# A change to a kernel

A Trainium2 kernel in raw Bass. Each change is traced through the code before it is run; then its result is given, and at the end why.

## The inputs

From the reference program:

~~~python
D_MODEL = 1024
BATCH = 1
SEQ = 256
DEPTH = 1
DEC_BATCH = 8
DEC_SEQ = 4
PAST_LEN = 2048
PAGE_SIZE = 128
POOL_WINDOWS = (2, 4, 8, 16)
POOL_GROUPS = len(POOL_WINDOWS)
POOL_GROUP_DIM = 128
POOL_DIM = POOL_GROUPS * POOL_GROUP_DIM
POOL_BUF = max(POOL_WINDOWS) - 1
N_HEADS = 8
HEAD_DK = 128
HEAD_DV = 128
QK_DIM = N_HEADS * HEAD_DK
V_DIM = N_HEADS * HEAD_DV
CONV_WIDTH = 4
CONV_DIM = 2 * QK_DIM + V_DIM
DELTA_CHUNK = 64
N_GROUPS = 4
EXPERTS_PER_GROUP = 8
N_EXPERTS = N_GROUPS * EXPERTS_PER_GROUP
TOP_K = 2
D_EXPERT = 256
IN_DIM = POOL_DIM + CONV_DIM + 2 * N_HEADS + V_DIM + 2 * D_MODEL
SPLITS = [int(s) for s in np.cumsum([POOL_DIM, CONV_DIM, N_HEADS, N_HEADS, V_DIM, D_MODEL])]
EPS = 1e-6
kernel_name = 'hybrid_pool_gdn_hmoe_step'
_drawn_inputs = setup_inputs
def setup_inputs(seed: int = 0) -> dict:
    key = jax.random.key(seed)
    ks = jax.random.split(key, 28)
    f32 = jnp.float32
    L = DEPTH
    def nrm(k, shape, scale):
        return jax.random.normal(k, shape, f32) * scale
    dt = jax.random.uniform(ks[11], (L, N_HEADS), f32, 0.001, 0.1)
    return {
        'x_prompt': nrm(ks[0], (BATCH, SEQ, D_MODEL), 1.0),
        'x_sample': nrm(ks[1], (DEC_BATCH, DEC_SEQ, D_MODEL), 1.0),
        'cache_pool': nrm(ks[2], (L, DEC_BATCH, POOL_BUF, POOL_DIM), 1.0),
        'cache_conv': nrm(ks[3], (L, DEC_BATCH, CONV_WIDTH - 1, CONV_DIM), 1.0),
        'state_delta': nrm(ks[4], (L, DEC_BATCH, N_HEADS, HEAD_DK, HEAD_DV), 0.3),
        'norm1_w': 1.0 + nrm(ks[5], (L, D_MODEL), 0.02),
        'w_in': nrm(ks[6], (L, D_MODEL, IN_DIM), D_MODEL ** -0.5),
        'w_pool': nrm(ks[7], (L, POOL_GROUPS, POOL_GROUP_DIM, POOL_GROUP_DIM), POOL_GROUP_DIM ** -0.5),
        'pool_scale': 1.0 + nrm(ks[8], (L, POOL_DIM), 0.1),
        'w_conv': nrm(ks[9], (L, CONV_WIDTH, CONV_DIM), CONV_WIDTH ** -0.5),
        'a_log': jnp.log(jax.random.uniform(ks[10], (L, N_HEADS), f32, 1.0, 16.0)),
        'dt_bias': jnp.log(jnp.expm1(dt)),
        'o_norm_w': 1.0 + nrm(ks[12], (L, HEAD_DV), 0.02),
        'w_branch_pool': nrm(ks[13], (L, POOL_DIM, D_MODEL), POOL_DIM ** -0.5),
        'w_branch_delta': nrm(ks[14], (L, V_DIM, D_MODEL), V_DIM ** -0.5),
        'w_out': nrm(ks[15], (L, D_MODEL, D_MODEL), D_MODEL ** -0.5),
        'norm2_w': 1.0 + nrm(ks[16], (L, D_MODEL), 0.02),
        'w_router_group': nrm(ks[17], (L, D_MODEL, N_GROUPS), D_MODEL ** -0.5),
        'b_router_group': nrm(ks[18], (L, N_GROUPS), 0.01),
        'w_router_expert': nrm(ks[19], (L, D_MODEL, N_GROUPS, EXPERTS_PER_GROUP), D_MODEL ** -0.5),
        'b_router_expert': nrm(ks[20], (L, N_GROUPS, EXPERTS_PER_GROUP), 0.01),
        'w_gate': nrm(ks[21], (L, N_EXPERTS, D_MODEL, D_EXPERT), D_MODEL ** -0.5),
        'w_up': nrm(ks[22], (L, N_EXPERTS, D_MODEL, D_EXPERT), D_MODEL ** -0.5),
        'w_down': nrm(ks[23], (L, N_EXPERTS, D_EXPERT, D_MODEL), D_EXPERT ** -0.5),
        'final_norm_w': 1.0 + nrm(ks[24], (D_MODEL,), 0.02),
    }
def setup_inputs(seed=0):
    import zlib
    import numpy as np
    out = dict(_drawn_inputs(seed))
    spreads = {}
    factors = {'b_router_expert': 5.374, 'final_norm_w': 2.856}
    for name, (base, spread) in spreads.items():
        noise = np.random.default_rng([zlib.crc32(name.encode()), seed]).standard_normal(out[name].shape)
        drawn = base * np.exp(spread * noise) if base else spread * noise
        out[name] = __import__('jax').numpy.asarray(drawn.astype(out[name].dtype))
    for name, factor in factors.items():
        out[name] = (out[name] * factor).astype(out[name].dtype)
    return out
~~~

## The kernel

This version passes the check below. Parts that the changes do not touch are left out, as marked.

~~~python
from contextlib import ExitStack
import concourse.bass as bass
from concourse import mybir
F32 = mybir.dt.float32
I32 = mybir.dt.int32
U32 = mybir.dt.uint32
ALU = mybir.AluOpType
ACT = mybir.ActivationFunctionType
AX = mybir.AxisListType
P = 128
D = 1024
KD = D // P
TP = 256
BD, TD = 8, 4
TS = BD * TD
T = TP + TS
TILES = [P, P, TS]
NT = len(TILES)
H = 8
DK = 128
NG = 4
PBUF = 15
CW = 4
NQKV = 3 * H
# ... lines 25 to 36 left out
SLOT = 8 * 256
RA = 6
PROJ = ([QKV_C + P * c for c in range(NQKV)] + [POOL_C + P * g for g in range(NG)]
        + [Z_C + P * h for h in range(H)] + [GATE_C + P * m for m in range(2 * KD)])
N_V, N_POOL, N_Z, N_GATE, N_PROJ = 2 * H, NQKV, NQKV + NG, NQKV + NG + H, len(PROJ)
IN_ITEMS = N_PROJ // 2
BP_ITEMS, BD_ITEMS, WO_ITEMS = 2, 4, 4
A_ITEMS = IN_ITEMS + BP_ITEMS + BD_ITEMS + WO_ITEMS
ARENA = 50560
CE = CW - 1 + TP
EW = CE + BD * (CW - 1 + TD)
PE0 = PBUF + TP
EPW = PE0 + BD * (PBUF + TD)
NACC = EW - (CW - 1)
RAWC = CE - (CW - 1)
# ... lines 52 to 57 stand in the diff
                norm2_w, w_router_group, b_router_group, w_router_expert, b_router_expert, w_gate,
                w_up, w_down, final_norm_w, y_prompt, y_sample, new_pool_prompt, new_conv_prompt,
                new_delta_prompt, new_pool_sample, new_conv_sample, new_delta_sample):
    x_rows = [x_prompt[0, 0:P, :], x_prompt[0, P:TP, :], x_sample.rearrange("b t d -> (b t) d")]
    y_rows = [y_prompt[0, 0:P, :], y_prompt[0, P:TP, :], y_sample.rearrange("b t d -> (b t) d")]
# ... lines 63 to 69 left out
    with ExitStack() as ctx:
# ... lines 71 to 74 left out
        ps = [ctx.enter_context(nc.psum_tensor(f"ps{i}", [P, 512], F32)) for i in range(8)]
# ... lines 76 to 79 left out
            def take(self, n, parts=P):
                self.at += n
                assert self.at <= ARENA, self.at
                return arena[0:parts, self.at - n:self.at]
        slots = [arena[:, SLOT * i:SLOT * (i + 1)] for i in range(2 * RA)]
        low = Cut(RA * SLOT)
        AT = low.take(2 * H * P).rearrange("p (g i) -> p g i", i=P)
        X = low.take(2 * H * P).rearrange("p (g i) -> p g i", i=P)
        XT = low.take(2 * H * P).rearrange("p (g i) -> p g i", i=P)
        aqT = low.take(2 * H * P).rearrange("p (g i) -> p g i", i=P)
        Sd = low.take(2 * BD * P).rearrange("p (u b v) -> p u b v", u=2, b=BD)
        rows_d = low.take(4 * H * TS).rearrange("p (r h i) -> p r h i", r=4, h=H)
        rbd_room = low.take(4 * H * TS)
        rbd = rbd_room[0:TS, :].rearrange("p (r h i) -> p r h i", r=4, h=H)
        assert low.at <= 2 * RA * SLOT
        conv_raw = arena[0:BD * (CW - 1), RA * SLOT:RA * SLOT + NQKV * P]
        pool_raw = arena[0:BD * PBUF, RA * SLOT + NQKV * P:RA * SLOT + NQKV * P + NG * P]
        pooled = Sd.rearrange("p u b v -> p (u b v)")[:, 0:NG * T].rearrange("p (g t) -> p g t", g=NG)
        dec = Cut(RA * SLOT)
# ... lines 99 to 105 stand in the diff
        hT = high.take(KD * T).rearrange("p (k t) -> p k t", k=KD)
        merged = hT
        qkvT = high.take(NQKV * T).rearrange("p (c t) -> p c t", c=NQKV)
        zT = high.take(H * T).rearrange("p (c t) -> p c t", c=H)
        gT = high.take(2 * KD * T).rearrange("p (c t) -> p c t", c=2 * KD)
        xt = gT.rearrange("p c t -> p (c t)")[:, 0:NT * D].rearrange("p (n d) -> p n d", n=NT)
        work0 = high.at
        E = [high.take(EW) for _ in range(3)]
        EP = [high.take(EPW) for _ in range(2)]
# ... lines 115 to 120 left out
        oTok = stage.rearrange("p (n d) -> p n d", n=NT)
        ypT = high.take(NG * T).rearrange("p (g t) -> p g t", g=NG)
# ... lines 123 to 135 left out
        wab = rb_room[:, P + NG * P:P + NG * P + KD * 2 * H].rearrange("p (k n) -> p k n", k=KD)
# ... lines 137 to 139 left out
        prod = wk.take(256)
        egd = wk.take(H * TS).rearrange("p (h i) -> p h i", h=H)
        tmpd = wk.take(H * TS).rearrange("p (h i) -> p h i", h=H)
        Dd = wk.take(H * TS).rearrange("p (h i) -> p h i", h=H)
        Nd = wk.take(H * TS).rearrange("p (h i) -> p h i", h=H)
# ... lines 145 to 151 stand in the diff
        Y = [RB[:, 0, :], RB[:, 1, :]]
        rbf = RB.rearrange("p r t -> p (r t)")
# ... lines 154 to 160 stand in the diff
            n = 1
            for d in dims:
                n *= d
            v = sc[:, scat[0]:scat[0] + n]
# ... lines 165 to 175 left out
        brk, nber, kds, eGl = scal(NT, H), scal(NT, H), scal(NT, H), scal(NT, H)
        eGd = scal(H, BD)
        oss, orr = scal(NT, H), scal(NT, H)
# ... lines 179 to 181 left out
        bmask, invc = sb_small[:, 24:24 + BD], sb_small[:, 32:48]
# ... lines 183 to 214 left out
        get = sb("get", [P, TBL], I32)
        idc = sb("idc", [P, 4], I32)
        ecst = sb("ecst", [P, 2, NE])
        more_i = sb("more_i", [P, 1], I32)
# ... lines 219 to 225 stand in the diff
            for d in dims:
                n *= d
            v = r[:, :, rcat[0]:rcat[0] + n]
            rcat[0] += n
# ... lines 230 to 242 left out
        S = Sems()
        ring_in = [sem(f"ring_in{i}") for i in range(2 * RA)]
# ... lines 245 to 254 left out
        free = [0] * N_PROJ
# ... lines 256 to 259 left out
        def _(sp):
            for n in range(NT):
                sp.dma_start(xt[0:TILES[n], n, :], x_rows[n]).then_inc(S["x_in"], 16)
            sp.dma_start(wab, w_in[0, :, AB_C:Z_C].rearrange("(k p) n -> p k n", p=P)).then_inc(S["misc_in"], 16)
            for i in range(A_ITEMS):
# ... lines 265 to 267 left out
                to = slots[i % RA]
                if i < IN_ITEMS:
                    c = PROJ[2 * i]
                    src = w_in[0, :, c:c + 256].rearrange("(k p) n -> p k n", p=P)
                elif i < IN_ITEMS + BP_ITEMS:
                    c = 512 * (i - IN_ITEMS)
                    src = w_branch_pool[0, :, c:c + 512].rearrange("(k p) n -> p k n", p=P)
                else:
# ... lines 276 to 278 left out
                    src = w[0, :, c:c + 256].rearrange("(k p) n -> p k n", p=P)
                sp.dma_start(to.rearrange("p (k n) -> p k n", n=src.shape[2]), src).then_inc(ring_in[i % RA], 16)
            def expert_weights(i, u, w):
                for j, (t, ex) in enumerate([(w_gate, 0), (w_up, 0), (w_gate, 1), (w_up, 1), (w_down, 0), (w_down, 1)]):
                    if isinstance(i, int):
                        src = t[0, w + ex]
# ... lines 285 to 290 left out
                    else:
                        src = t[0, bass.ds(w + ex, 1)].rearrange("e a b -> (e a) b")
# ... lines 293 to 297 left out
                    sp.dma_start(slots[RA * u + j].rearrange("p (a n) -> p a n", a=a),
                                 src.rearrange("(p a) n -> p a n", a=a)).then_inc(ring_in[RA * u + j], 16)
# ... lines 300 to 307 left out
        def _(pool):
            chain = [0]
            def link(ins):
                chain[0] += 1
                ins.then_inc(S["pool_chain"], 1)
                pool.wait_ge(S["pool_chain"], chain[0])
# ... lines 314 to 421 left out
            def column(table, p, to, n):
                src = table[:, p:p + 1] if isinstance(p, int) else table[:, bass.ds(p, 1)]
# ... lines 424 to 454 left out
        def _(act):
            chain = [0]
            def link(ins):
                chain[0] += 1
                ins.then_inc(S["act_chain"], 1)
                act.wait_ge(S["act_chain"], chain[0])
# ... lines 461 to 476 left out
            def load_state(h, again):
                act.dma_start(Sd[:, h % 2], state_delta[0, :, h].rearrange("b k v -> k b v")).then_inc(
                    S[f"s{'2' if again else ''}_in{h % 2}"], 16)
            act.wait_ge(S["x_in"], 16 * NT)
            act.wait_ge(S["sc_one"], 1)
            for n, m in enumerate(TILES):
                nc.scalar.activation(hT.rearrange("p k t -> p (k t)")[0:m, 0:D], xt[0:m, n, :], ACT.Square,
                                     accum_out=ss1[0:m, n:n + 1]).then_inc(S["sq_sum"], 1)
# ... lines 485 to 493 left out
            def evac(n):
                act.wait_ge(S["proj"], n + 1)
                src = ps[n % 2]
                if n < NQKV:
# ... lines 498 to 502 left out
                    dst, at, lead, w = E[n % 3], CW - 1, CE, CW - 1
                elif n < N_Z:
# ... lines 505 to 508 left out
                    dst, at, lead, w = EP[g % 2], PBUF, PE0, PBUF
# ... lines 510 to 518 left out
                else:
                    nc.scalar.activation(gT[:, n - N_GATE, :], src[:, 0:T], ACT.Tanh, scale=0.5).then_inc(S["proj_free"], 1)
            def silu(n):
                act.wait_ge(S["conv"], n + 1)
                nc.scalar.activation(qkvT[:, n, 0:TP], C[n % 2][:, 0:TP], ACT.Silu).then_inc(S["silu"], 1)
# ... lines 524 to 526 left out
                nc.scalar.activation(qkvT[:, n, T - TD:T], C[n % 2][:, NACC - TD:NACC], ACT.Silu).then_inc(S["silu"], 1)
                if n < N_V:
# ... lines 529 to 531 left out
                    nc.scalar.activation(SQ[n % 2], qkvT[:, n, :], ACT.Square).then_inc(S["sqd"], 1)
            def raw_rows(j):
                act.wait_ge(S["raw_t"], 4 * j + 4)
                nc.scalar.activation(stage[0:RAWN, 512 * j:512 * j + 512], ps[2 + j % 2][0:RAWN, :],
                                     ACT.Copy).then_inc(S["raw_ev"], 1)
            for n in range(NQKV):
# ... lines 538 to 540 left out
                if n == 3:
                    act.wait_ge(S["g_scal"], 1)
                    nc.scalar.activation(t1, Gc, ACT.Exp).then_inc(S["g_exp"], 1)
                    nc.scalar.activation(kds, kds, ACT.Exp).then_inc(S["g_exp"], 1)
# ... lines 545 to 555 left out
            for b_ in range(BD):
                at = CW - 1 + 7 * b_ + TD
                act.dma_start(new_conv_sample[0, b_], stage[at:at + CW - 1, :]).then_inc(S["stage_out"], 16)
            def rows_exp(h):
                act.wait_ge(S["dt"], 2 * h + 2)
                nc.scalar.activation(egq, ps[3][:, P:TP], ACT.Exp).then_inc(S["expd"], 1)
# ... lines 562 to 568 left out
            act.wait_ge(S["stage_out"], 16 * (1 + BD))
            act.wait_ge(S["newp_t"], NG)
            nc.scalar.activation(stage[0:PBUF, 0:512], ps[2][0:PBUF, :], ACT.Copy).then_inc(S["newp_ev"], 1)
            nc.scalar.activation(stage[0:TS, 512:1024], ps[6][0:TS, :], ACT.Copy).then_inc(S["newp_ev"], 1)
            act.wait_ge(S["newp_ev"], 2)
            act.dma_start(new_pool_prompt[0, 0], stage[0:PBUF, 0:512]).then_inc(S["newo"], 16)
            for b_ in range(BD):
                act.dma_start(new_pool_sample[0, b_, PBUF - TD:PBUF, :],
                              stage[TD * b_:TD * b_ + TD, 512:1024]).then_inc(S["newo"], 16)
# ... lines 578 to 584 left out
            nc.scalar.activation(rows_f[:, 0:512], ps[3][:, :], ACT.Copy).then_inc(S["dec_act"], 1)
            nc.scalar.activation(rows_f[:, 512:1024], ps[4][:, :], ACT.Copy).then_inc(S["dec_act"], 1)
            act.wait_ge(S["dec_act"], 1)
            nc.scalar.activation(egd, rows_d[:, 0], ACT.Exp).then_inc(S["dec_act"], 1)
            act.wait_ge(S["decdve"], 1)
# ... lines 590 to 594 left out
            for j in range(4):
                act.wait_ge(S["xt_pe"], j + 1)
                nc.scalar.activation(XT[:, 4 * j:4 * j + 4, :].rearrange("p g i -> p (g i)"), ps[2 + j][:, :],
                                     ACT.Copy).then_inc(S["xt_ev"], 1)
            for n in range(3 * H):
                if n in GATE_AT:
                    evac(GATE_AT[n])
                act.wait_ge(S["y_pe"], n + 1)
# ... lines 603 to 647 stand in the diff
                act.wait_ge(S["sdn_dve"], 2 * h + 2)
                act.dma_start(new_delta_sample[0, :, h].rearrange("b k v -> k b v"), Sd[:, h % 2]).then_inc(S["sd_out"], 16)
                if h + 2 < H:
                    act.wait_ge(S["sd_out"], 16 * (h + 1))
                    load_state(h + 2, True)
            act.wait_ge(S["y_done"], 6)
            for n, m in enumerate(TILES):
                act.dma_start(xr[0:m, n, :], x_rows[n]).then_inc(S["xr_in"], 16)
            act.wait_ge(S["bd_dve"], KD)
# ... lines 657 to 659 left out
            for n, m in enumerate(TILES):
                nc.scalar.activation(xg[n % 2][0:m, :], x2[0:m, n, :], ACT.Square,
                                     accum_out=ss1[0:m, n:n + 1]).then_inc(S["sq_sum"], 1)
# ... lines 663 to 668 left out
            for j in range(2):
                for t, m in enumerate(TILES):
                    act.wait_ge(S["h2_t"], NT * j + t + 1)
                    nc.scalar.activation(h2T[:, 4 * j:4 * j + 4, P * t:P * t + m],
                                         ps[NT * j + t][:, 0:4 * m].rearrange("p (k t) -> p k t", k=4),
                                         ACT.Copy).then_inc(S["h2_ev"], 1)
# ... lines 675 to 682 left out
            def results(q, v, cnt):
                act.wait_ge(S["m_dn"], q + 1)
                wait_from(S[f"dn_out{v}"], cnt * 16)
                nc.scalar.activation(dn[v][:, 0:512], ps[5][:, :], ACT.Copy).then_inc(S["m_dnA"], 1)
            def act_rows(q, v):
                act.wait_ge(S["m_aT"], q + 1)
                nc.scalar.activation(actT[v].rearrange("p c t -> p (c t)"), ps[4][:, 0:FE], ACT.Copy).then_inc(S["m_aTev"], 1)
            def pair(i, u):
# ... lines 691 to 693 left out
                nc.scalar.activation(xgT[u][:, 4:8, :].rearrange("p k t -> p (k t)"), ps[1][:, :],
                                     ACT.Copy).then_inc(S["m_TevA"], 1)
# ... lines 696 to 715 left out
            for n, m in enumerate(TILES):
                act.wait_ge(S["fin_sum"], n + 1)
                nc.scalar.activation(xg[n % 2][0:m, :], x2[0:m, n, :], ACT.Square,
                                     accum_out=ss1[0:m, n:n + 1]).then_inc(S["sq_sum"], 1)
# ... lines 720 to 727 left out
            act.wait_ge(S["out_dma"], 32)
        @block.tensor
        def _(pe):
            mm = nc.tensor.matmul
            def flip(out, in_, m):
                return nc.tensor.transpose(out, in_, ident[0:m, 0:m])
# ... lines 734 to 761 left out
            def proj(n):
                item = n // 2
# ... lines 764 to 772 left out
            def squares(n):
# ... lines 774 to 801 left out
            def new_pool(g):
                pe.wait_ge(S["proj_free"], free[N_POOL + g])
# ... lines 804 to 807 left out
                flip(ps[6][0:TS, g * P:(g + 1) * P], C[g % 2][:, 0:TS], P).then_inc(S["newp_t"], 1)
            def pool_mix(g):
# ... lines 810 to 814 left out
                mm(ps[7][:, 0:T], wpool[:, g, :], pooled[:, g, :], start=True, stop=True).then_inc(S["wp_pe"], 1)
# ... lines 816 to 822 left out
            def prep(h):
# ... lines 824 to 828 left out
                mm(ps[4][:, 0:TP], ones, RB[:, 2, :], start=True, stop=True).then_inc(S["rows"], 1)
# ... lines 830 to 848 left out
            for n in range(N_GATE, N_GATE + LEAD_GATES):
                proj(n)
                if n == N_GATE + 1:
                    pe.wait_ge(S["decdve"], 3)
# ... lines 853 to 860 left out
                if n == N_GATE + 3:
                    pe.wait_ge(S["dinv_dve"], 3)
                    for h in range(H):
                        last = mm(ps[6][0:TS, TS * h:TS * h + TS], IAd[0:TS, h, :], N2d[0:TS, h, :], start=True, stop=True)
                    last.then_inc(S["dinv_pe"], 1)
            pe.wait_ge(S["diag"], 16 * 17 + 16 * 8)
            pe.wait_ge(S["newp_ev"], 2)
            pe.wait_ge(S["decdve"], 3)
            pe.wait_ge(S["dec_act"], 2)
            for j in range(4):
# ... lines 871 to 876 stand in the diff
                if n == 0:
                    pe.wait_ge(S["xt_ev"], 4)
                if n >= 2:
                    pe.wait_ge(S["y_ev"], n - 1)
                if n >= H:
                    pe.wait_ge(S["merge"], n - H + 1)
                for c in range(2):
                    last = mm(ps[2 + n % 2][:, P * c:P * c + P], am[n % 2][:, P * c:P * c + P], X[:, 2 * h + c, :],
                              start=True, stop=True)
                last.then_inc(S["y_pe"], 1)
            def merge_x(n):
# ... lines 888 to 891 left out
                for c in range(2):
                    if L < 2:
                        mm(ps[4 + n % 2][:, P * c:P * c + P], XT[:, 2 * h + c, :], Y[n % 2][:, P * c:P * c + P],
                           start=True, stop=True)
                    last = mm(ps[4 + n % 2][:, TP + P * c:TP + P * c + P], Y[n % 2][:, P * c:P * c + P],
                              XT[:, 2 * h + c, :], start=True, stop=True)
                last.then_inc(S["xx_pe"], 1)
            for n in range(3 * H + 1):
                if n in GATE_AT:
                    proj(GATE_AT[n])
                if n < 3 * H:
# ... lines 903 to 908 stand in the diff
                    pe.wait_ge(S["kd_done"], n - 1)
                bank = ps[2 + n % 2]
                flip(bank[:, 0:P], qkvT[:, 2 * H + h, P * c:P * c + P], P)
                last = flip(bank[:, P:2 * P], qkvT[:, H + h, P * c:P * c + P], P)
                if c == 1:
                    pe.wait_ge(S["s_ev"], h + 1)
                    last = mm(bank[:, 2 * P:3 * P], qkvT[:, H + h, P:TP], St[:, h, :], start=True, stop=True)
                last.then_inc(S["vt_pe"], 1)
            def scan_b(n):
                c, h = divmod(n, H)
# ... lines 919 to 925 stand in the diff
                pe.wait_ge(S["kd_done"], n + 1)
                if n >= 2:
# ... lines 928 to 948 stand in the diff
                if 1 <= n < 2 * H + 1:
# ... lines 950 to 1011 stand in the diff
                if d % 2 == 0:
                    ring_wait(item)
                if d >= 2:
                    pe.wait_ge(S["bd_dve"], d - 1)
                w = slots[item % RA].rearrange("p (k n) -> p k n", k=KD)
                for k in range(KD):
# ... lines 1018 to 1023 stand in the diff
                ring_wait(item)
                w = slots[item % RA].rearrange("p (k n) -> p k n", k=KD)
                for t, m in enumerate(TILES):
# ... lines 1027 to 1029 left out
                    for k in range(KD):
                        last = mm(ps[4 + n % 2][0:m, 0:256], merged[:, k, P * t:P * t + m], w[:, k, :],
# ... lines 1032 to 1059 left out
            def loaded(u, j, i):
                base = -(-(A_ITEMS - j) // RA) if u == 0 else 0
                pe.wait_ge(ring_in[RA * u + j], (i + 1 + base) * 16)
# ... lines 1063 to 1118 left out
        def _(dve):
            V = nc.vector
            chain = [0]
            def link(ins):
                chain[0] += 1
                ins.then_inc(S["dve_chain"], 1)
                dve.wait_ge(S["dve_chain"], chain[0])
# ... lines 1126 to 1128 left out
            def spread(v, m, n):
                return v.unsqueeze(2).to_broadcast([m, v.shape[1], n])
# ... lines 1131 to 1220 left out
            def window(g):
# ... lines 1222 to 1225 left out
                src, w = e, 1
                for L in range(g + 1):
                    dst = wa[L % 2]
                    link(V.tensor_tensor(dst[:, 2 * w - 1:EPW], src[:, 2 * w - 1:EPW], src[:, w - 1:EPW - w], ALU.add))
                    src, w = dst, 2 * w
# ... lines 1231 to 1280 left out
            V.tensor_scalar(Dd[0:TS], Dd[0:TS], 0.0, None, ALU.min).then_inc(S["decdve"], 1)
# ... lines 1282 to 1292 left out
            V.tensor_tensor(rows_d[:, 1], rows_d[:, 1], egd, ALU.mult).then_inc(S["decdve"], 1)
            V.tensor_tensor(Nd[0:TS], Nd[0:TS], S4[:, :].unsqueeze(1).to_broadcast([TS, H, TS]), ALU.mult).then_inc(S["decdve"], 1)
# ... lines 1295 to 1308 left out
            dve.wait_ge(S["decdve"], 3)
# ... lines 1310 to 1318 left out
            V.tensor_tensor(TTd, Nd[0:TS], d_bank(6), ALU.add).then_inc(S["dinv_dve"], 1)
            def mask_level(n):
# ... lines 1321 to 1323 left out
                V.tensor_tensor(am[n % 2].rearrange("p (c t) -> p c t", c=2), AT[:, 2 * h:2 * h + 2, :],
                                lvl[L].unsqueeze(1).to_broadcast([P, 2, P]), ALU.mult).then_inc(S["atm"], 1)
# ... lines 1326 to 1344 left out
            def scan_r(n):
# ... lines 1346 to 1348 left out
                if n >= 2:
                    dve.wait_ge(S["vn_pe"], n - 1)
                    dve.wait_ge(S["s_pe"], n - 1)
                ins = V.tensor_scalar(R[n % 2], bank[:, 0:P], beta[:, c, h:h + 1], None, ALU.mult)
                if c == 1:
                    link(ins)
                    ins = V.scalar_tensor_tensor(R[n % 2], bank[:, 2 * P:3 * P], nber[:, c, h:h + 1], R[n % 2],
                                                 ALU.mult, ALU.add)
                ins.then_inc(S["R_done"], 1)
                V.tensor_scalar(kd[n % 2], bank[:, P:2 * P], kds[:, c, h:h + 1], None, ALU.mult).then_inc(S["kd_done"], 1)
            def scan_s(n):
                c, h = divmod(n, H)
                dve.wait_ge(S["s_pe"], n + 1)
                if c == 0:
                    ins = V.tensor_copy(St[:, h, :], ps[0][:, 0:P])
                else:
# ... lines 1365 to 1421 stand in the diff
                m = TILES[t]
                dve.wait_ge(S["wo_pe"], n + 1)
                cols = slice(256 * j, 256 * j + 256)
                V.scalar_tensor_tensor(x2[0:m, t, cols], ps[4 + n % 2][0:m, 0:256], 0.5, xr[0:m, t, cols],
                                       ALU.mult, ALU.add).then_inc(S["wo_dve"], 1)
            dve.wait_ge(S["sq_sum"], NT + NT)
            V.tensor_scalar(rs1, ss1, 1.0 / D, EPS, ALU.mult, ALU.add).then_inc(S["mean_sq"], 1)
# ... lines 1429 to 1446 left out
            V.tensor_tensor(eg4, lg[:, :, 0:NGR], mx8[:, :, 0:1].to_broadcast([P, NT, NGR]), ALU.subtract).then_inc(S["rt_d"], 1)
# ... lines 1448 to 1457 left out
            V.tensor_tensor(ed, mx8[:, :, 1:2], mx8[:, :, 0:1], ALU.subtract).then_inc(S["rt_d"], 1)
# ... lines 1459 to 1463 left out
            V.tensor_tensor(picks, oh[0], oh[1], ALU.add).then_inc(S["rt_d"], 1)
# ... lines 1465 to 1488 left out
            V.tensor_scalar(more_i[:, :], itf, float(PAIRS // 2), -float(PAIRS // 2), ALU.mult, ALU.add).then_inc(S["route"], 1)
# ... lines 1490 to 1553 left out
~~~

## The check

Each version is built for the chip and then run in the instruction-level simulator with its race detector on. The run must end, and the outputs must be finite and agree with the reference within bounds. A version can fail by a data race, a semaphore race, a deadlock, NaN or inf, wrong values, a read of memory that it has not written, or a refusal by the build. The simulator fills memory that was never written with NaN and refuses most reads of bytes that still belong to an earlier tile.

## Change 1, to the kernel above

~~~diff
--- before.py
+++ after.py
@@ -52,6 +52,9 @@
 RAWN = EW - RAWC
 LEAD_GATES = 6
 GATE_AT = {2 * j: N_GATE + LEAD_GATES + j for j in range(2 * KD - LEAD_GATES)}
+STATE_AT = {2 * h + 2: h for h in range(H)}
+BP_AT = {2 * d + 2: d for d in range(KD)}
+KDD_AT, RTD_AT, VND_AT, OD_AT, ODT_AT = 1, 3, 5, 7, 9
 PEEL = 2
 def hybrid_step(nc, x_prompt, x_sample, cache_pool, cache_conv, state_delta, norm1_w, w_in, w_pool,
                 pool_scale, w_conv, a_log, dt_bias, o_norm_w, w_branch_pool, w_branch_delta, w_out,
@@ -99,7 +102,9 @@
         Rd = dec.take(H * P, TS).rearrange("p (h e) -> p h e", h=H)
         vnd = dec.take(H * P, TS).rearrange("p (h e) -> p h e", h=H)
         kdd = dec.take(H * P, TS).rearrange("p (h e) -> p h e", h=H)
-        vx = dec.take(BD * P, TS).rearrange("p (b e) -> p b e", b=BD)
+        St = dec.take(H * P).rearrange("p (h v) -> p h v", h=H)
+        vx = [v.rearrange("p (b e) -> p b e", b=BD) for v in
+              (Rd.rearrange("p h e -> p (h e)"), St.rearrange("p h v -> p (h v)")[0:TS, :])]
         assert dec.at <= RA * SLOT + 2 * 2 * H * P
         high = Cut(2 * RA * SLOT)
         base_b = high.at
@@ -145,7 +150,6 @@
         IAd = wk.take(H * TS).rearrange("p (h i) -> p h i", h=H)
         N2d = wk.take(H * TS).rearrange("p (h i) -> p h i", h=H)
         aqd = wk.take(H * TS).rearrange("p (h i) -> p h i", h=H)
-        St = hT.rearrange("p k t -> p (k t)")[:, 0:H * P].rearrange("p (h v) -> p h v", h=H)
         TTd = wk.take(H * TS, TS).rearrange("p (h i) -> p h i", h=H)
         assert wk.at <= work1, (wk.at, work1)
         am = [Dt, RB[:, 2, :]]
@@ -154,7 +158,7 @@
         R = [rbf[:, 0:P], rbf[:, P:2 * P]]
         vn = [rbf[:, 2 * P:3 * P], rbf[:, 3 * P:4 * P]]
         kd = [rbf[:, 4 * P:5 * P], rbf[:, 5 * P:6 * P]]
-        osq = qkvT.rearrange("p c t -> p (c t)")[:, 0:NT * D].rearrange("p (n d) -> p n d", n=NT)
+        osq = [prod[:, 0:P], prod[:, P:2 * P]]
         sc = sb("sc", [P, 640])
         scat = [0]
         def scal(*dims):
@@ -219,7 +223,7 @@
         strU = sb("strU", [P, P])
         ones_eps = sb_small[:, 0:1]
         RTd, oTd = N2d, IAd
-        sdv = ps[1][:, :].rearrange("p (h r t) -> p h r t", h=H, r=2)
+        sdv = ps[7][:, :].rearrange("p (h r t) -> p h r t", h=H, r=2)
         rcat = [0]
         def rcut(*dims):
             n = 1
@@ -603,45 +607,47 @@
                 if n >= 2:
                     act.wait_ge(S["xx_pe"], n - 1)
                 nc.scalar.activation(Y[n % 2], ps[2 + n % 2][:, 0:TP], ACT.Copy).then_inc(S["y_ev"], 1)
+                if n - 1 in STATE_AT:
+                    h = STATE_AT[n - 1]
+                    act.wait_ge(S["sd_pe"], h + 1)
+                    load_state((h + 2) % H, h + 2 >= H)
             def scan_vn(n):
                 act.wait_ge(S["vn_pe"], n + 1)
                 if n >= 2:
                     act.wait_ge(S["s_pe"], n - 1)
-                nc.scalar.activation(vn[n % 2], ps[4 + n % 2][:, 0:P], ACT.Copy).then_inc(S["vn_ev"], 1)
+                nc.scalar.activation(vn[n % 2], ps[4][:, P * (n % 2):P * (n % 2) + P], ACT.Copy).then_inc(S["vn_ev"], 1)
+            squares = [0]
+            def o_square(src, t, h):
+                n, m = squares[0], TILES[t]
+                squares[0] += 1
+                if n >= 2:
+                    act.wait_ge(S["osq"], n - 1)
+                nc.scalar.activation(osq[n % 2][0:m], src, ACT.Square,
+                                     accum_out=oss[0:m, t, h:h + 1]).then_inc(S["osq"], 1)
             def scan_o(n):
                 c, h = divmod(n, H)
                 act.wait_ge(S["o_pe"], n + 1)
-                nc.scalar.activation(oTok[:, c, h * P:(h + 1) * P], ps[6 + n % 2][:, 0:P], ACT.Copy).then_inc(S["oev"], 1)
+                src = ps[6][:, P * (n % 2):P * (n % 2) + P]
+                nc.scalar.activation(oTok[:, c, h * P:(h + 1) * P], src, ACT.Copy).then_inc(S["oev"], 1)
+                o_square(src, c, h)
             act.wait_ge(S["newo"], 16 * (1 + BD))
             for n in range(2 * H + 1):
+                if n in (RTD_AT, VND_AT, ODT_AT):
+                    done, to, ev = {RTD_AT: ("rtd_t", Rd, "rtd_ev"), VND_AT: ("vnd_pe", vnd, "vnd_ev"),
+                                    ODT_AT: ("od_t", None, "od_ev")}[n]
+                    act.wait_ge(S[done], 1)
+                    for j in range(2):
+                        dst = oTok[0:TS, 2, 512 * j:512 * j + 512] if to is None else to[:, 4 * j:4 * j + 4, :].rearrange("p h e -> p (h e)")
+                        nc.scalar.activation(dst, ps[5 + 2 * j][0:TS, :], ACT.Copy).then_inc(S[ev], 1)
+                    if n == ODT_AT:
+                        for h in range(H):
+                            o_square(ps[5 + 2 * (h // 4)][0:TS, P * (h % 4):P * (h % 4) + P], 2, h)
                 if n < 2 * H:
                     scan_vn(n)
                 if n >= 1:
                     scan_o(n - 1)
-                if 2 <= n < H:
-                    act.wait_ge(S["sd_pe"], n - 1)
-                    load_state(n, False)
-                if H <= n < H + 2:
-                    act.wait_ge(S["sd_pe"], n - 1)
-                    load_state(n - H, True)
             act.wait_ge(S["s_ev"], 2 * H)
             act.dma_start(new_delta_prompt[0, 0].rearrange("h k v -> k h v"), St).then_inc(S["out_dma"], 16)
-            act.wait_ge(S["rtd_t"], 1)
-            for j in range(2):
-                nc.scalar.activation(Rd[:, 4 * j:4 * j + 4, :].rearrange("p h e -> p (h e)"), ps[2 + j][0:TS, :],
-                                     ACT.Copy).then_inc(S["rtd_ev"], 1)
-            act.wait_ge(S["vnd_pe"], 1)
-            for j in range(2):
-                nc.scalar.activation(vnd[:, 4 * j:4 * j + 4, :].rearrange("p h e -> p (h e)"), ps[4 + j][0:TS, :],
-                                     ACT.Copy).then_inc(S["vnd_ev"], 1)
-            act.wait_ge(S["od_t"], 1)
-            for j in range(2):
-                nc.scalar.activation(oTok[0:TS, 2, 512 * j:512 * j + 512], ps[2 + j][0:TS, :],
-                                     ACT.Copy).then_inc(S["od_ev"], 1)
-            act.wait_ge(S["od_ev"], 2)
-            act.wait_ge(S["oev"], 2 * H)
-            for t, m in enumerate(TILES):
-                nc.scalar.activation(osq[0:m, t], oTok[0:m, t], ACT.Square).then_inc(S["osq"], 1)
             act.wait_ge(S["mean_sq"], 1 + 1)
             nc.scalar.activation(orr, orr, ACT.Sqrt).then_inc(S["root"], 1)
             for h in range(H):
@@ -871,6 +877,13 @@
                 for q in range(4):
                     last = flip(ps[2 + j][:, P * q:P * q + P], X[:, 4 * j + q, :], P)
                 last.then_inc(S["xt_pe"], 1)
+            def state_products(h):
+                pe.wait_ge(S[f"s_in{h % 2}"], 16 * (h // 2 + 1))
+                for b_ in range(BD):
+                    at = TP + TD * b_
+                    last = mm(sdv[:, h, :, TD * b_:TD * b_ + TD], Sd[:, h % 2, b_, :], qkvT[:, h:h + H + 1:H, at:at + TD],
+                              start=True, stop=True)
+                last.then_inc(S["sd_pe"], 1)
             def merge_y(n):
                 L, h = divmod(n, H)
                 pe.wait_ge(S["atm"], n + 1)
@@ -903,6 +916,8 @@
                     merge_y(n)
                 if n >= 1:
                     merge_x(n - 1)
+                if n in STATE_AT:
+                    state_products(STATE_AT[n])
             def scan_a(n):
                 c, h = divmod(n, H)
                 if n >= 2:
@@ -919,7 +934,7 @@
                 pe.wait_ge(S["R_done"], n + 1)
                 if n >= 2:
                     pe.wait_ge(S["vn_ev"], n - 1)
-                mm(ps[4 + n % 2][:, 0:P], XT[:, 2 * h + c, :], R[n % 2], start=True, stop=True).then_inc(S["vn_pe"], 1)
+                mm(ps[4][:, P * (n % 2):P * (n % 2) + P], XT[:, 2 * h + c, :], R[n % 2], start=True, stop=True).then_inc(S["vn_pe"], 1)
             def scan_c(n):
                 c, h = divmod(n, H)
                 pe.wait_ge(S["vn_ev"], n + 1)
@@ -928,21 +943,31 @@
                     pe.wait_ge(S["oev"], n - 1)
                 if n >= 1:
                     pe.wait_ge(S["s_ev"], n)
+                o = ps[6][:, P * (n % 2):P * (n % 2) + P]
                 if c == 1:
-                    mm(ps[6 + n % 2][:, 0:P], qkvT[:, h, P:TP], St[:, h, :], start=True, stop=False)
-                mm(ps[6 + n % 2][:, 0:P], aqT[:, 2 * h + c, :], vn[n % 2], start=(c == 0), stop=True).then_inc(S["o_pe"], 1)
+                    mm(o, qkvT[:, h, P:TP], St[:, h, :], start=True, stop=False)
+                mm(o, aqT[:, 2 * h + c, :], vn[n % 2], start=(c == 0), stop=True).then_inc(S["o_pe"], 1)
                 mm(ps[0][:, 0:P], kd[n % 2], vn[n % 2], start=True, stop=True).then_inc(S["s_pe"], 1)
-            def state_products(h):
-                pe.wait_ge(S[f"s_in{h % 2}"], 16 * (h // 2 + 1))
-                for b_ in range(BD):
-                    at = TP + TD * b_
-                    last = mm(sdv[:, h, :, TD * b_:TD * b_ + TD], Sd[:, h % 2, b_, :], qkvT[:, h:h + H + 1:H, at:at + TD],
-                              start=True, stop=True)
-                last.then_inc(S["sd_pe"], 1)
+            def by_rows(src, done):
+                for h in range(H):
+                    last = flip(ps[5 + 2 * (h // 4)][0:TS, P * (h % 4):P * (h % 4) + P], src(h), P)
+                last.then_inc(S[done], 1)
+            def ring_wait(item):
+                pe.wait_ge(ring_in[item % RA], 16 * (item // RA + 1))
+            def branch_pool(d):
+                item = IN_ITEMS + d // 4
+                if d % 4 == 0:
+                    ring_wait(item)
+                if d >= 1:
+                    pe.wait_ge(S["bp_dve"], d)
+                w = slots[item % RA].rearrange("p (k n) -> p k n", k=NG)
+                for k in range(NG):
+                    last = mm(ps[1][:, 0:T], w[:, k, P * (d % 4):P * (d % 4) + P], ypT[:, k, :],
+                              start=(k == 0), stop=(k == NG - 1))
+                last.then_inc(S["bp_pe"], 1)
             pe.wait_ge(S["merge"], 3 * H)
             pe.wait_ge(S["proj_free"], free[N_PROJ - 1])
             pe.wait_ge(S["dinv_dve"], 4)
-            pe.wait_ge(S["decdve"], 2)
             for n in range(2 * H + 2):
                 if n < 2 * H:
                     scan_a(n)
@@ -950,62 +975,49 @@
                     scan_b(n - 1)
                 if n >= 2:
                     scan_c(n - 2)
-                if 1 <= n <= H:
-                    state_products(n - 1)
-            pe.wait_ge(S["rtd"], 1)
-            for h in range(H):
-                last = flip(ps[2 + h // 4][0:TS, P * (h % 4):P * (h % 4) + P], RTd[:, h, :], P)
-            last.then_inc(S["rtd_t"], 1)
-            pe.wait_ge(S["rtd_ev"], 2)
-            pe.wait_ge(S["vn_ev"], 2 * H)
-            for h in range(H):
-                last = mm(ps[4 + h // 4][0:TS, P * (h % 4):P * (h % 4) + P], TTd[:, h, :], Rd[:, h, :], start=True, stop=True)
-            last.then_inc(S["vnd_pe"], 1)
-            pe.wait_ge(S["vnd_ev"], 2)
-            pe.wait_ge(S["oev"], 2 * H)
-            for h in range(H):
-                mm(ps[6][:, TS * h:TS * h + TS], vnd[:, h, :], aqd[0:TS, h, :], start=True, stop=True)
-            for h in range(H):
-                last = flip(ps[4 + h // 4][0:TS, P * (h % 4):P * (h % 4) + P], qkvT[:, H + h, TP:T], P)
-            last.then_inc(S["kdd_pe"], 1)
-            pe.wait_ge(S["od_dve"], 1)
-            for h in range(H):
-                last = flip(ps[2 + h // 4][0:TS, P * (h % 4):P * (h % 4) + P], oTd[:, h, :], P)
-            last.then_inc(S["od_t"], 1)
-            pe.wait_ge(S["kdd_ev"], 2)
-            pe.wait_ge(S["s_ev"], 2 * H)
-            for h in range(H):
+                if n in BP_AT:
+                    branch_pool(BP_AT[n])
+                if n == KDD_AT:
+                    pe.wait_ge(S["rtd"], 1)
+                    by_rows(lambda h: qkvT[:, H + h, TP:T], "kdd_pe")
+                if n == RTD_AT:
+                    pe.wait_ge(S["kdd_ev"], 2)
+                    by_rows(lambda h: RTd[:, h, :], "rtd_t")
+                if n == VND_AT:
+                    pe.wait_ge(S["rtd_ev"], 2)
+                    for h in range(H):
+                        last = mm(ps[5 + 2 * (h // 4)][0:TS, P * (h % 4):P * (h % 4) + P], TTd[:, h, :], Rd[:, h, :],
+                                  start=True, stop=True)
+                    last.then_inc(S["vnd_pe"], 1)
+                if n == OD_AT:
+                    pe.wait_ge(S["vnd_ev"], 2)
+                    for h in range(H):
+                        last = mm(ps[5][:, TS * h:TS * h + TS], vnd[:, h, :], aqd[0:TS, h, :], start=True, stop=True)
+                    last.then_inc(S["vnd_pe"], 1)
+                if n == ODT_AT:
+                    pe.wait_ge(S["od_dve"], 1)
+                    by_rows(lambda h: oTd[:, h, :], "od_t")
+            def decode_state(h):
                 pe.wait_ge(S["vx_done"], h + 1)
                 if h >= 1:
                     pe.wait_ge(S["sdn_dve"], 2 * h)
                 for j in range(2):
-                    last = mm(ps[j][:, :], kdd[:, h, :], vx[:, 4 * j:4 * j + 4, :].rearrange("p b e -> p (b e)"),
+                    last = mm(ps[j][:, :], kdd[:, h, :], vx[h % 2][:, 4 * j:4 * j + 4, :].rearrange("p b e -> p (b e)"),
                               start=True, stop=True)
                 last.then_inc(S["sdn_pe"], 1)
+            pe.wait_ge(S["s_ev"], 2 * H)
+            pe.wait_ge(S["bp_dve"], KD)
+            for h in range(2):
+                decode_state(h)
             for j in range(2):
                 for t, m in enumerate(TILES):
                     pe.wait_ge(S["on"], t + 1)
                     if j == 0 and t == 0:
-                        pe.wait_ge(S["od_ev"], 2)
-                        pe.wait_ge(S["kdd_ev"], 2)
+                        pe.wait_ge(S["osq"], 3 * H)
                     for q in range(4):
                         h = 4 * j + q
                         last = flip(ps[2 + NT * j + t][:, q * m:(q + 1) * m], oTok[0:m, t, h * P:(h + 1) * P], m)
                     last.then_inc(S["ot_pe"], 1)
-            def ring_wait(item):
-                pe.wait_ge(ring_in[item % RA], 16 * (item // RA + 1))
-            pe.wait_ge(S["sdn_dve"], 2 * H)
-            for d in range(KD):
-                item = IN_ITEMS + d // 4
-                if d % 4 == 0:
-                    ring_wait(item)
-                if d >= 2:
-                    pe.wait_ge(S["bp_dve"], d - 1)
-                w = slots[item % RA].rearrange("p (k n) -> p k n", k=NG)
-                for k in range(NG):
-                    last = mm(ps[d % 2][:, 0:T], w[:, k, P * (d % 4):P * (d % 4) + P], ypT[:, k, :],
-                              start=(k == 0), stop=(k == NG - 1))
-                last.then_inc(S["bp_pe"], 1)
             pe.wait_ge(S["y_done"], 6)
             for d in range(KD):
                 item = IN_ITEMS + BP_ITEMS + d // 2
@@ -1018,6 +1030,8 @@
                     last = mm(ps[2 + d % 2][:, 0:T], w[:, k, P * (d % 2):P * (d % 2) + P], zT[:, k, :],
                               start=(k == 0), stop=(k == KD - 1))
                 last.then_inc(S["bd_pe"], 1)
+                if 2 <= d + 1 < H:
+                    decode_state(d + 1)
             pe.wait_ge(S["bd_dve"], KD)
             for j in range(WO_ITEMS):
                 item = IN_ITEMS + BP_ITEMS + BD_ITEMS + j
@@ -1365,57 +1379,71 @@
                     ins = V.scalar_tensor_tensor(St[:, h, :], St[:, h, :], eGl[:, 1, h:h + 1], ps[0][:, 0:P],
                                                  ALU.mult, ALU.add)
                 ins.then_inc(S["s_ev"], 1)
+            def branch_pool(d):
+                dve.wait_ge(S["bp_pe"], d + 1)
+                V.scalar_tensor_tensor(gT[:, d, :], gT[:, d, :], 1.0, ps[1][:, 0:T], ALU.add, ALU.mult).then_inc(S["bp_dve"], 1)
+            def spread_v(h):
+                if h >= 2:
+                    dve.wait_ge(S["sdn_pe"], h - 1)
+                V.tensor_tensor(vx[h % 2], vnd[:, h, :].unsqueeze(1).to_broadcast([TS, BD, P]),
+                                spread(bmask[0:TS], TS, P), ALU.mult).then_inc(S["vx_done"], 1)
+            def new_state(h):
+                dve.wait_ge(S["sd_mul"], h + 1)
+                dve.wait_ge(S["sdn_pe"], h + 1)
+                for j in range(2):
+                    v = Sd[:, h % 2, 4 * j:4 * j + 4, :].rearrange("p b e -> p (b e)")
+                    V.tensor_tensor(v, v, ps[j][:, :], ALU.add).then_inc(S["sdn_dve"], 1)
             dve.wait_ge(S["merge"], 3 * H)
             dve.wait_ge(S["xx_pe"], 3 * H)
+            dve.wait_ge(S["sd_pe"], H)
+            link(V.tensor_tensor(tmpd, sdv[:, :, 1, :], rows_d[:, 1], ALU.mult))
+            link(V.tensor_tensor(RTd, qkvT[:, 2 * H:3 * H, TP:T], rows_d[:, 3], ALU.mult))
+            link(V.tensor_copy(oTd, sdv[:, :, 0, :]))
+            V.tensor_tensor(RTd, RTd, tmpd, ALU.subtract).then_inc(S["rtd"], 1)
+            dve.wait_ge(S["proj_free"], free[N_PROJ - 1])
             for n in range(2 * H + 2):
                 if n < 2 * H:
                     scan_r(n)
                 if n >= 2:
                     scan_s(n - 2)
-            dve.wait_ge(S["sd_pe"], H)
-            link(V.tensor_tensor(tmpd, sdv[:, :, 1, :], rows_d[:, 1], ALU.mult))
-            link(V.tensor_tensor(RTd, qkvT[:, 2 * H:3 * H, TP:T], rows_d[:, 3], ALU.mult))
-            V.tensor_tensor(RTd, RTd, tmpd, ALU.subtract).then_inc(S["rtd"], 1)
-            dve.wait_ge(S["kdd_pe"], 1)
-            for j in range(2):
-                V.tensor_tensor(kdd[:, 4 * j:4 * j + 4, :], ps[4 + j][0:TS, :].rearrange("p (h e) -> p h e", h=4),
-                                spread(kds[0:TS, 2, 4 * j:4 * j + 4], TS, P), ALU.mult).then_inc(S["kdd_ev"], 1)
-            link(V.tensor_copy(oTd, sdv[:, :, 0, :]))
-            V.tensor_tensor(oTd, oTd, ps[6][:, 0:H * TS].rearrange("p (h t) -> p h t", h=H), ALU.add).then_inc(S["od_dve"], 1)
-            dve.wait_ge(S["osq"], NT)
-            for t, m in enumerate(TILES):
-                link(V.tensor_reduce(oss[0:m, t, :], osq[0:m, t].rearrange("p (h e) -> p h e", h=H), AX.X, ALU.add))
+                if n in BP_AT:
+                    branch_pool(BP_AT[n])
+                if n == KDD_AT:
+                    dve.wait_ge(S["kdd_pe"], 1)
+                    for j in range(2):
+                        V.tensor_tensor(kdd[:, 4 * j:4 * j + 4, :], ps[5 + 2 * j][0:TS, :].rearrange("p (h e) -> p h e", h=4),
+                                        spread(kds[0:TS, 2, 4 * j:4 * j + 4], TS, P), ALU.mult).then_inc(S["kdd_ev"], 1)
+                if n == OD_AT:
+                    dve.wait_ge(S["vnd_pe"], 2)
+                    V.tensor_tensor(oTd, oTd, ps[5][:, 0:H * TS].rearrange("p (h t) -> p h t", h=H), ALU.add).then_inc(S["od_dve"], 1)
+                if n == OD_AT + 1:
+                    spread_v(0)
+            dve.wait_ge(S["osq"], 3 * H)
             V.tensor_scalar(orr, oss, 1.0 / P, EPS, ALU.mult, ALU.add).then_inc(S["mean_sq"], 1)
+            dve.wait_ge(S["out_dma"], 32)
+            spread_v(1)
             dve.wait_ge(S["root"], 1 + 1)
             link(V.reciprocal(orr, orr))
             for t, m in enumerate(TILES):
                 v = oTok[0:m, t].rearrange("p (h e) -> p h e", h=H)
                 V.tensor_tensor(v, v, spread(orr[0:m, t, :], m, P), ALU.mult).then_inc(S["on"], 1)
-            for h in range(H):
-                if h >= 1:
-                    dve.wait_ge(S["sdn_pe"], h)
-                V.tensor_tensor(vx, vnd[:, h, :].unsqueeze(1).to_broadcast([TS, BD, P]),
-                                spread(bmask[0:TS], TS, P), ALU.mult).then_inc(S["vx_done"], 1)
-                dve.wait_ge(S["sd_mul"], h + 1)
-                dve.wait_ge(S["sdn_pe"], h + 1)
-                for j in range(2):
-                    v = Sd[:, h % 2, 4 * j:4 * j + 4, :].rearrange("p b e -> p (b e)")
-                    V.tensor_tensor(v, v, ps[j][:, :], ALU.add).then_inc(S["sdn_dve"], 1)
+            for h in range(2):
+                new_state(h)
+                spread_v(h + 2)
             for j in range(2):
                 for t, m in enumerate(TILES):
                     dve.wait_ge(S["ot_pe"], NT * j + t + 1)
                     v = zT[:, 4 * j:4 * j + 4, P * t:P * t + m]
                     V.scalar_tensor_tensor(v, ps[2 + NT * j + t][:, 0:4 * m].rearrange("p (h t) -> p h t", h=4),
                                            smallT[:, 108:109], v, ALU.mult, ALU.mult).then_inc(S["y_done"], 1)
-            dve.wait_ge(S["out_dma"], 32)
-            for d in range(KD):
-                dve.wait_ge(S["bp_pe"], d + 1)
-                V.scalar_tensor_tensor(merged[:, d, :], gT[:, d, :], 1.0, ps[d % 2][:, 0:T], ALU.add, ALU.mult).then_inc(S["bp_dve"], 1)
-            dve.wait_ge(S["bp_dve"], KD)
             for d in range(KD):
                 dve.wait_ge(S["bd_pe"], d + 1)
                 link(V.scalar_tensor_tensor(gT[:, KD + d, :], gT[:, KD + d, :], 1.0, ps[2 + d % 2][:, 0:T], ALU.add, ALU.mult))
-                V.tensor_tensor(merged[:, d, :], merged[:, d, :], gT[:, KD + d, :], ALU.add).then_inc(S["bd_dve"], 1)
+                V.tensor_tensor(merged[:, d, :], gT[:, d, :], gT[:, KD + d, :], ALU.add).then_inc(S["bd_dve"], 1)
+                if 2 <= d + 1 < H:
+                    new_state(d + 1)
+                    if d + 3 < H:
+                        spread_v(d + 3)
             dve.wait_ge(S["xr_in"], 16 * NT)
             for n in range(NT * WO_ITEMS):
                 j, t = divmod(n, NT)
~~~

### Trace

1. The hunks in order.
   - Constants: `STATE_AT`, `BP_AT` and five slot numbers 1, 3, 5, 7, 9.
   - `dec`: `St` moves here, and `vx` becomes a pair over `Rd` and `St`.
   - `St` leaves `hT`.
   - `osq` becomes two halves of `prod`.
   - `sdv` moves from ps[1] to ps[7].
   - ACT: state loads move into the merge loop. vn moves to halves of ps[4] and o to halves of ps[6]. Squares use `accum_out`, and the decode copies move into the scan.
   - PE: state products move into merge, branch_pool moves to ps[1], the decode stages go to ps[5]/ps[7], and `decode_state` is spread over bd.
   - DVE: mirrors all of this.

2. Space and aliases. `dec` takes Rd, vnd, kdd and St, 4 × 1024, so it ends at RA*SLOT + 4096, which meets the assert exactly. Rd and vnd lie on `AT`; kdd and St lie on `X`. Could `X` or `AT` still be read? DVE waits `merge` 3H and `xx_pe` 3H before its first write. `xx_pe` follows every `merge_y` on PE, and DVE itself reads `AT`. Rd is written by ACT after `rtd_t`, which PE issues after `rtd`. Closed.

3. `vx[0]` = Rd: `spread_v(0)` runs at n = 8, and DVE waited `vnd_pe` 2 at n = 7, after PE's product from Rd. That product also waited `vnd_ev` 2, so vnd is written. `vx[1]` = St: `dve.wait_ge(S["out_dma"], 32)` precedes it, so the store of St has landed. ACT issues that store before waiting on `mean_sq`, so there is no cycle.

4. State loads. PE does `state_products(h)` at n = 2h+2. ACT waits `sd_pe` h+1 at n = 2h+3, after its own `y_ev`. Load h+2 is needed by PE at n = 2h+6, whose `merge_y` waits `y_ev` 2h+5, so nothing circles. h = 6 and 7 load 0 and 1 with `s2_in`. The first two loads stand in left-out lines; the scan region held none of them. DVE reads all of ps[7] only after `sd_pe` H, and PE reuses ps[7] only after `rtd`. Uses of ps[7] before merge are partly left out.

5. Scan-loop deadlock test.
   - PE n = 1 waits `rtd`, which DVE gives before its loop. PE n = 3 waits `kdd_ev` 2 from DVE n = 1.
   - ACT n = 3 waits `rtd_t`. PE iteration 3 needs only `vn_ev` 2 and no ACT iteration 3 result.
   - PE n = 5 waits `rtd_ev` 2. ACT n = 5 waits `vnd_pe` 1; PE iteration 5 needs at most `vn_ev` 4, from ACT n = 3.
   - PE n = 7 waits `vnd_ev` 2, DVE n = 7 waits `vnd_pe` 2, and PE n = 9 waits `od_dve`. ACT n = 9 waits `od_t`; PE's `scan_c(7)` needs `vn_ev` 8 from ACT n = 7.
   - branch_pool(d): PE at n = 2d+2 waits `bp_dve` d, given by DVE at n = 2d.

   There is no cycle.

6. Squares. 16 from the scan plus 8 from decode give 24 = `3 * H`, the value both waiters use. The waits `osq` n-1 protect the halves of `prod`.
   In `scan_o`, `oev` is raised by the Copy, while `o_square` reads the same PSUM half afterwards. Can PE overwrite it? `scan_c(n)` waits `vn_ev` n+1, raised by `scan_vn(n)`, which ACT issues after `o_square(n-2)`. The Trainium skill's PSUM page calls ScalarE's queue strict FIFO, so the bytes of that half are protected by this route.

7. The banks under the halves. ps[4] was a pair of banks and is now one: `mm(ps[4][:, P * (n % 2):...` on PE and `nc.scalar.activation(vn[n % 2], ps[4][:, P * (n % 2):...` on ACT. Does anything keep ACT's read of vn(n-1) apart from PE's write of vn(n)?
   - `scan_b(n)` waits `R_done` n+1 and `vn_ev` n-1. With n = 3: `R_done` 4 and `vn_ev` 2, meaning copies 0 and 1 are done. Copy 2 needs only `vn_pe` 3, which `scan_b(2)` raised one PE iteration earlier.
   - Between them PE runs `scan_c(1)` (`vn_ev` 2) and `scan_a(4)` (`kd_done` 3). The `R_done` 4 route is DVE `scan_r(3)`, which waits `vn_pe` 2 and `s_pe` 2; `s_pe` 2 is `scan_c(1)`.
   - The decode block at PE n = 3 adds `kdd_ev`, which is DVE's.

   No path carries `vn_ev` 3. ACT's read of columns 0:128 and PE's write of columns 128:256 of bank 4, all partitions, are unordered.

8. A middle trip agrees. For n = 12, `scan_b(12)` waits `vn_ev` 11, while copy 11 needs `vn_ev` 12. ps[6] has the same shape: `scan_c(n)` waits `oev` n-1 and `vn_ev` n+1, but o(n-1) is copied and squared by ACT after `scan_vn(n)`. PE writes the other half of bank 6 meanwhile.
   The skill's PSUM page says a TensorE write and a ScalarE read on one bank and quadrant collide even at disjoint columns, and that the guard must be by bank. Before the change these were `ps[4 + n % 2]` and `ps[6 + n % 2]`, separate banks.

9. Accumulation in ps[6]: for c = 1 the start=True and start=False matmuls are adjacent on PE. No other group opens in bank 6 between them, so the cleared bits do no harm. Branch_pool has ps[1] alone, fully gated by `bp_dve`.

10. Tail. `decode_state(0)` and `decode_state(1)` wait `vx_done` and `sdn_dve`. DVE gives `new_state(0)` after `on`, which depends on ACT's root only. At d = 1 PE runs `decode_state(2)`, needing `vx_done` 3 and `sdn_dve` 4, both given before y_done. DVE then does `new_state(2)` and `spread_v(4)`, which waits `sdn_pe` 3. The last `decode_state(7)` comes at d = 6, with `vx_done` 8 from d = 4. OT flips reuse ps[2]..ps[7] after `osq` 3H, which implies every scan read. `merged` lands in `hT`, no longer holding St. Closed.

11. Weighing. Bytes, counts and deadlock all close. What remains is the PE write against the ACT read in banks 4 and 6, unordered by semaphores from the first trips on. That is a bank conflict under the rule of step 7. The remaining doubt is whether the detector flags disjoint columns in one bank; if it compares only bytes, the version runs through. The forecast is a data race by PSUM bank, first on ps[4].

Verdict before the run: it fails with a data race (chance of passing: 39 in 100).

### Result

The version failed with a data race.

~~~text
PsumBankConflict: PSUM bank conflict (core 0): Activation READ(ps4) and the earlier PE WRITE(ps4) both use PSUM bank 4, partitions 0-31, and nothing orders them: the earlier instruction is PE instruction #884 and engine Activation is only synchronized with PE instructions through #873.
Prior Instruction I-2689 :  PE Matmult wait:S[R_done]>=2 out=[dt.float32@ps4_set+128:[[512, 128], [1, 128]]] in=[dt.float32@arena_set+48047:[[50560, 128], [1, 128]], dt.float32@arena_set+16640:[[50560, 128], [1, 128]]] start_tensor_calc=True stop_tensor_calc=True tile_size=(128, 128) tile_position=(0, 0)  update:S[vn_pe]++1
Current Instruction I-1161 : ACT Activation wait:S[vn_pe]>=1 out=[dt.float32@arena_set+48175:[[50560, 128], [1, 128]]] in=[dt.float32@ps4_set:[[512, 128], [1, 128]], 0, 1, 0] func=ActivationFunctionType.Copy  update:S[vn_ev]++1
~~~

## Trying a fix

Step 7 found this fault. The PE write at `ps4_set+128` waiting `R_done` 2 is `scan_b(1)`; the ACT read waiting `vn_pe` 1 is `scan_vn(0)`. Bank 4 needs `vn_ev` n first. Step 8's bank 6 needs `oev` n and the matching `osq`.

~~~diff
--- before.py
+++ after.py
@@ -933,6 +933,6 @@
                 c, h = divmod(n, H)
                 pe.wait_ge(S["R_done"], n + 1)
-                if n >= 2:
-                    pe.wait_ge(S["vn_ev"], n - 1)
+                if n >= 1:
+                    pe.wait_ge(S["vn_ev"], n)
                 mm(ps[4][:, P * (n % 2):P * (n % 2) + P], XT[:, 2 * h + c, :], R[n % 2], start=True, stop=True).then_inc(S["vn_pe"], 1)
             def scan_c(n):
@@ -940,6 +940,7 @@
                 pe.wait_ge(S["vn_ev"], n + 1)
                 pe.wait_ge(S["kd_done"], n + 1)
-                if n >= 2:
-                    pe.wait_ge(S["oev"], n - 1)
+                if n >= 1:
+                    pe.wait_ge(S["oev"], n)
+                    pe.wait_ge(S["osq"], n if n <= H else n + H)
                 if n >= 1:
                     pe.wait_ge(S["s_ev"], n)
~~~

Each PE write to bank 4 or 6 now follows ACT's last read there. Squares 0 to 7 precede the eight decode squares at ACT n = 9, so `scan_c(9)` needs `osq` 17, which is n + H. PE reaches `scan_c(n)` at iteration n + 2, while ACT gives the square at iteration n, so no cycle arises. The risk left is a second fault, likely in early uses of ps[7] or `ypT` on left-out lines. Chance of passing: 77 in 100.

The patched version passed the check.

The run confirms that every wait in both hunks can be met and that the checker finds no further fault; it was not run on a chip. Both hunks went in together, so neither is proven alone. The patch cures the fault. `oev` n is implied by the `osq` count, as ACT copies before it squares. Given up is the overlap of PE's write to one half with ACT's read of the other. The early uses of ps[7] and `ypT` were a guess at left-out lines, and nothing failed there.

## Why change 1 failed

The rule is the one step 8 takes from the Trainium skill's PSUM page: two engines on one bank and quadrant conflict even at disjoint columns. That page says a TensorE write against a ScalarE read raises `PSUM_COLLISION` and returns wrong data, so a chip would be harmed whenever the two overlap. Before the change `ps[4 + n % 2]` kept them in separate banks, and a wait for the read two trips back guarded the reuse.

The trace in hindsight. Step 7 decided it, though its trips started at n = 3, while the message names the write of n = 1, which had no `vn_ev` wait at all. Its "needs only `vn_pe` 3" leaves out that copy 2 also waits `s_pe` 1, which `scan_c(0)` raised before `scan_b(2)`, so the finding stands.

Step 3, "That product also waited `vnd_ev` 2": the product from Rd, at n = 5, waits `rtd_ev` 2. The one that waits `vnd_ev` 2 is the later product from vnd at n = 7, which raises `vnd_pe` to 2, so the conclusion holds.

Step 5, "needs only `vn_ev` 2": PE iteration 3 also waits `R_done` 3, `kd_done` 2, `s_ev` 1 and `kdd_ev` 2, though of ACT's counts that one suffices. Step 10, "depends on ACT's root only": DVE also waits `osq` 24, `out_dma` 32, and in `new_state(0)` `sd_mul` 1 and `sdn_pe` 1. Of the two calls that step 10 begins with, only `decode_state(1)` waits `sdn_dve`; `decode_state(0)` waits `vx_done` alone. Step 11, "the rule of step 7": the rule is in step 8.

The result settles that, for a PE write and an ACT read in one PSUM bank and quadrant, the checker flags disjoint columns too. Step 8's second fault, bank 6, was not reported by any run; the patched version closes it as well. Step 4 leans on left-out lines for the first loads.

To carry over. When a ping-pong pair of PSUM banks is folded into halves of one bank, recheck each write against the other engine's read of the previous half: the wait must cover read n-1, not n-2.
